# Start-up transposes and gain loading reworked, one attention step moved, and the last MLP product's PSUM layout split

A Trainium2 kernel in Tile, reviewed for correctness before it was run.

## The reference

~~~python
import jax, jax.numpy as jnp
from jax import lax
import numpy as np
D_MODEL = 1024
BATCH = 1
SEQ = 512
DEPTH = 2
ATT_HEADS = 8
ATT_KV_HEADS = 2
ATT_HEAD_DIM = 64
ATT_GROUP = ATT_HEADS // ATT_KV_HEADS
WINDOW = 128
ATT_BLOCK = 128
ROPE_DIM = ATT_HEAD_DIM // 4
ROPE_THETA = 500000.0
M_HEADS = 4
M_QK_DIM = 64
M_V_DIM = 128
M_CHUNK = 64
D_FF = 4 * D_MODEL
EPS = 1e-6
ATT_Q_W = ATT_HEADS * ATT_HEAD_DIM
ATT_KV_W = ATT_KV_HEADS * ATT_HEAD_DIM
M_QK_W = M_HEADS * M_QK_DIM
M_V_W = M_HEADS * M_V_DIM
IN_WIDTHS = (ATT_Q_W, ATT_KV_W, ATT_KV_W, M_QK_W, M_QK_W, M_V_W, M_V_W, 2 * M_HEADS, 2 * D_MODEL)
D_IN = sum(IN_WIDTHS)
kernel_name = "hybrid_swa_mlstm_gated_block"
def rmsnorm(x, gain):
    x32 = x.astype(jnp.float32)
    inv = lax.rsqrt(jnp.mean(x32 * x32, axis=-1, keepdims=True) + EPS)
    return (x32 * inv).astype(x.dtype) * gain
def rope_tables(seq_len):
    pos = jnp.arange(seq_len, dtype=jnp.float32)
    inv_freq = ROPE_THETA ** (-jnp.arange(0, ROPE_DIM, 2, dtype=jnp.float32) / ROPE_DIM)
    ang = pos[:, None] * inv_freq[None, :]
    return jnp.cos(ang), jnp.sin(ang)
def partial_rope(x, cos, sin):
    half = ROPE_DIM // 2
    x1 = x[..., :half].astype(jnp.float32)
    x2 = x[..., half:ROPE_DIM].astype(jnp.float32)
    c = cos[None, :, None, :]
    s = sin[None, :, None, :]
    return jnp.concatenate([(x1 * c - x2 * s).astype(x.dtype),
                            (x2 * c + x1 * s).astype(x.dtype),
                            x[..., ROPE_DIM:]], axis=-1)
def sliding_window_attention(q, k, v, sinks):
    B, S, _, hd = q.shape
    nb = S // ATT_BLOCK
    qb = q.reshape(B, nb, ATT_BLOCK, ATT_KV_HEADS, ATT_GROUP, hd)
    def with_prev(t):
        tb = t.reshape(B, nb, ATT_BLOCK, ATT_KV_HEADS, hd)
        prev = jnp.pad(tb, ((0, 0), (1, 0), (0, 0), (0, 0), (0, 0)))[:, :-1]
        return jnp.concatenate([prev, tb], axis=2)
    kb, vb = with_prev(k), with_prev(v)
    scores = jnp.einsum('bnqhgd,bnkhd->bnhgqk', qb, kb).astype(jnp.float32) * (hd ** -0.5)
    blk = jnp.arange(nb)[:, None, None]
    qpos = blk * ATT_BLOCK + jnp.arange(ATT_BLOCK)[None, :, None]
    kpos = (blk - 1) * ATT_BLOCK + jnp.arange(2 * ATT_BLOCK)[None, None, :]
    valid = (kpos >= 0) & (kpos <= qpos) & (qpos - kpos < WINDOW)
    scores = jnp.where(valid[None, :, None, None], scores, -jnp.inf)
    sink = sinks.astype(jnp.float32).reshape(ATT_KV_HEADS, ATT_GROUP)[None, None, :, :, None, None]
    m = jnp.maximum(jnp.max(scores, axis=-1, keepdims=True), sink)
    p = jnp.exp(scores - m)
    probs = (p / (jnp.sum(p, axis=-1, keepdims=True) + jnp.exp(sink - m))).astype(v.dtype)
    out = jnp.einsum('bnhgqk,bnkhd->bnqhgd', probs, vb)
    return out.reshape(B, S, ATT_HEADS * hd)
def mlstm_chunkwise(q, k, v, i_pre, f_pre):
    f32 = jnp.float32
    B, S, H, dk = q.shape
    dv = v.shape[-1]
    L = M_CHUNK
    nc = S // L
    def chunks(t):
        return t.astype(f32).reshape(B, nc, L, H, -1).transpose(0, 1, 3, 2, 4)
    q = chunks(q) * (dk ** -0.5)
    k = chunks(k)
    v = chunks(v)
    log_f = jax.nn.log_sigmoid(f_pre.astype(f32)).reshape(B, nc, L, H).transpose(0, 1, 3, 2)
    log_i = i_pre.astype(f32).reshape(B, nc, L, H).transpose(0, 1, 3, 2)
    b = jnp.cumsum(log_f, axis=-1)
    g = b[..., -1]
    w_end = g[..., None] - b + log_i
    m_loc = jnp.max(w_end, axis=-1)
    e = jnp.exp(w_end - m_loc[..., None])
    dC = jnp.einsum('bnhlv,bnhlk->bnhvk', v * e[..., None], k)
    dn = jnp.einsum('bnhl,bnhlk->bnhk', e, k)
    def step(carry, inp):
        C, n, m = carry
        dC_c, dn_c, g_c, m_loc_c = inp
        m_new = jnp.maximum(g_c + m, m_loc_c)
        a = jnp.exp(g_c + m - m_new)
        s = jnp.exp(m_loc_c - m_new)
        C_new = a[..., None, None] * C + s[..., None, None] * dC_c
        n_new = a[..., None] * n + s[..., None] * dn_c
        return (C_new, n_new, m_new), (C, n, m)
    init = (jnp.zeros((B, H, dv, dk), f32), jnp.zeros((B, H, dk), f32), jnp.zeros((B, H), f32))
    xs = (jnp.moveaxis(dC, 1, 0), jnp.moveaxis(dn, 1, 0), jnp.moveaxis(g, 1, 0), jnp.moveaxis(m_loc, 1, 0))
    _, (C_prev, n_prev, m_prev) = lax.scan(step, init, xs)
    C_prev = jnp.moveaxis(C_prev, 0, 1)
    n_prev = jnp.moveaxis(n_prev, 0, 1)
    m_prev = jnp.moveaxis(m_prev, 0, 1)
    causal = jnp.tril(jnp.ones((L, L), dtype=bool))
    log_d = jnp.where(causal, b[..., :, None] - b[..., None, :] + log_i[..., None, :], -jnp.inf)
    log_inter = b + m_prev[..., None]
    m_t = jnp.maximum(log_inter, jnp.max(log_d, axis=-1))
    w = jnp.exp(log_d - m_t[..., None]) * jnp.einsum('bnhlk,bnhsk->bnhls', q, k)
    a_inter = jnp.exp(log_inter - m_t)
    num = jnp.einsum('bnhls,bnhsv->bnhlv', w, v) + a_inter[..., None] * jnp.einsum('bnhvk,bnhlk->bnhlv', C_prev, q)
    den = jnp.sum(w, axis=-1) + a_inter * jnp.einsum('bnhk,bnhlk->bnhl', n_prev, q)
    h = num / jnp.maximum(jnp.abs(den), jnp.exp(-m_t))[..., None]
    return h.transpose(0, 1, 3, 2, 4).reshape(B, S, H, dv)
def hybrid_layer(x, cos, sin, norm_mix, w_in, att_q_norm, att_k_norm, att_sinks, m_gate_bias,
                 m_head_norm, w_att_branch, w_m_branch, w_out, norm_ffn, w_ff1, w_ff2):
    B, S, _ = x.shape
    h = rmsnorm(x, norm_mix)
    z = h @ w_in
    splits = [int(s) for s in np.cumsum(IN_WIDTHS)[:-1]]
    q_a, k_a, v_a, q_m, k_m, v_m, o_m, if_m, gates = jnp.split(z, splits, axis=-1)
    q_a = partial_rope(rmsnorm(q_a.reshape(B, S, ATT_HEADS, ATT_HEAD_DIM), att_q_norm), cos, sin)
    k_a = partial_rope(rmsnorm(k_a.reshape(B, S, ATT_KV_HEADS, ATT_HEAD_DIM), att_k_norm), cos, sin)
    v_a = v_a.reshape(B, S, ATT_KV_HEADS, ATT_HEAD_DIM)
    att = sliding_window_attention(q_a, k_a, v_a, att_sinks)
    i_pre, f_pre = jnp.split(if_m + m_gate_bias, 2, axis=-1)
    hm = mlstm_chunkwise(q_m.reshape(B, S, M_HEADS, M_QK_DIM),
                         k_m.reshape(B, S, M_HEADS, M_QK_DIM),
                         v_m.reshape(B, S, M_HEADS, M_V_DIM), i_pre, f_pre).astype(x.dtype)
    hm = rmsnorm(hm, m_head_norm.reshape(M_HEADS, M_V_DIM)).reshape(B, S, M_V_W)
    hm = hm * jax.nn.sigmoid(o_m)
    g_a, g_m = jnp.split(gates, 2, axis=-1)
    mixed = jax.nn.sigmoid(g_a) * (att @ w_att_branch) + jax.nn.sigmoid(g_m) * (hm @ w_m_branch)
    x = x + mixed @ w_out
    u = jax.nn.relu(rmsnorm(x, norm_ffn) @ w_ff1)
    return x + (u * u) @ w_ff2
def setup_inputs(seed: int = 0) -> dict:
    key = jax.random.key(seed)
    ks = jax.random.split(key, 16)
    nrm = jax.random.normal
    f32 = jnp.float32
    x = nrm(ks[0], (BATCH, SEQ, D_MODEL), f32)
    norm_mix = 1.0 + 0.02 * nrm(ks[1], (DEPTH, D_MODEL), f32)
    w_in = nrm(ks[2], (DEPTH, D_MODEL, D_IN), f32) * D_MODEL ** -0.5
    att_q_norm = 1.0 + 0.02 * nrm(ks[3], (DEPTH, ATT_HEAD_DIM), f32)
    att_k_norm = 1.0 + 0.02 * nrm(ks[4], (DEPTH, ATT_HEAD_DIM), f32)
    att_sinks = 0.5 * nrm(ks[5], (DEPTH, ATT_HEADS), f32)
    i_bias = -1.0 + 0.1 * nrm(ks[6], (DEPTH, M_HEADS), f32)
    f_bias = 3.0 + 0.5 * nrm(ks[7], (DEPTH, M_HEADS), f32)
    m_gate_bias = jnp.concatenate([i_bias, f_bias], axis=-1)
    m_head_norm = 1.0 + 0.02 * nrm(ks[8], (DEPTH, M_V_W), f32)
    w_att_branch = nrm(ks[9], (DEPTH, ATT_Q_W, D_MODEL), f32) * ATT_Q_W ** -0.5
    w_m_branch = nrm(ks[10], (DEPTH, M_V_W, D_MODEL), f32) * M_V_W ** -0.5
    w_out = nrm(ks[11], (DEPTH, D_MODEL, D_MODEL), f32) * D_MODEL ** -0.5
    norm_ffn = 1.0 + 0.02 * nrm(ks[12], (DEPTH, D_MODEL), f32)
    w_ff1 = nrm(ks[13], (DEPTH, D_MODEL, D_FF), f32) * D_MODEL ** -0.5
    w_ff2 = nrm(ks[14], (DEPTH, D_FF, D_MODEL), f32) * D_FF ** -0.5
    return {"x": x, "norm_mix": norm_mix, "w_in": w_in, "att_q_norm": att_q_norm,
            "att_k_norm": att_k_norm, "att_sinks": att_sinks, "m_gate_bias": m_gate_bias,
            "m_head_norm": m_head_norm, "w_att_branch": w_att_branch, "w_m_branch": w_m_branch,
            "w_out": w_out, "norm_ffn": norm_ffn, "w_ff1": w_ff1, "w_ff2": w_ff2}
def reference(x, norm_mix, w_in, att_q_norm, att_k_norm, att_sinks, m_gate_bias, m_head_norm,
              w_att_branch, w_m_branch, w_out, norm_ffn, w_ff1, w_ff2):
    cos, sin = rope_tables(x.shape[1])
    for layer in range(DEPTH):
        x = hybrid_layer(x, cos, sin, norm_mix[layer], w_in[layer], att_q_norm[layer],
                         att_k_norm[layer], att_sinks[layer], m_gate_bias[layer],
                         m_head_norm[layer], w_att_branch[layer], w_m_branch[layer],
                         w_out[layer], norm_ffn[layer], w_ff1[layer], w_ff2[layer])
    return x
_drawn_inputs = setup_inputs
def setup_inputs(seed=0):
    import zlib
    import numpy as np
    out = dict(_drawn_inputs(seed))
    spreads = {}
    factors = {'norm_mix': 3.077,
     'att_q_norm': 8.0,
     'att_k_norm': 8.0,
     'att_sinks': 33.714,
     'm_head_norm': 7.728}
    for name, (base, spread) in spreads.items():
        noise = np.random.default_rng([zlib.crc32(name.encode()), seed]).standard_normal(out[name].shape)
        drawn = base * np.exp(spread * noise) if base else spread * noise
        out[name] = __import__('jax').numpy.asarray(drawn.astype(out[name].dtype))
    for name, factor in factors.items():
        out[name] = (out[name] * factor).astype(out[name].dtype)
    return out
~~~

## The kernel before

This version passed the check below.

Parts that the change does not touch are left out, as marked.

~~~python
from contextlib import ExitStack
import concourse.bass as bass
import concourse.tile as tile
from concourse import mybir
from concourse._compat import with_exitstack
from concourse.masks import make_identity
F32 = mybir.dt.float32
F32R = mybir.dt.float32r
BF16 = mybir.dt.bfloat16
I32 = mybir.dt.int32
AF = mybir.ActivationFunctionType
ALU = mybir.AluOpType
AX = mybir.AxisListType
P = 128
T = 512
NB = T // P
D = 1024
KT = D // P
DFF = 4096
DEPTH = 2
EPS = 1e-6
HQ, HKV, HD = 8, 2, 64
MH, MQK, MV = 4, 64, 128
ROPE = 16
C_Q, C_K, C_V, C_QM, C_VM, C_OM, C_IF, C_G = 0, 512, 640, 768, 1280, 1792, 2304, 2312
NEG = -1.0e30
LN_EXP = "natural_log_exp_and_others"
@with_exitstack
def hybrid_kernel(ctx, tc, x, norm_mix, w_in, att_q_norm, att_k_norm, att_sinks, m_gate_bias,
# ... lines 30 to 43 left out
    const = ctx.enter_context(tc.tile_pool(name="const", bufs=1))
    small = ctx.enter_context(tc.tile_pool(name="small", bufs=3))
    inp = ctx.enter_context(tc.tile_pool(name="inp", bufs=2))
# ... lines 47 to 51 left out
    def pool(phase, name, bufs):
        now[name] = phase.enter_context(tc.tile_pool(name=name, bufs=bufs, reuse_waits="tile"))
        return now[name]
    def slot(dt=F32, shape=(P, T)):
        return now["act"].tile(list(shape), dt, tag="a", name=nm("a"))
    def temp(dt=F32):
        return now["tmp"].tile([P, T], dt, tag="t", name=nm("t"))
    def psum_pools(phase, aux_banks):
        for name, bufs in (("psum", 1), ("paux", aux_banks)):
            now[name] = phase.enter_context(tc.tile_pool(name=name, bufs=bufs, space=bass.MemoryType.PSUM,
                                                         reuse_waits="tile"))
    def bank():
        return now["psum"].tile([P, T], F32, tag="m", name=nm("mm"), bufs=5)
    def banks(which):
        return now["psum"].tile([P, 2, T], F32, tag=which, name=nm("mm"))
    def two_banks(which):
        if which == "f":
            return [now["psum"].tile([P, T], F32, tag=which + i, name=nm("mm")) for i in "ab"]
        both = banks(which)
        return [both[:, 0, :], both[:, 1, :]]
    def aux(shape=(P, T)):
        return now["paux"].tile(list(shape), F32, tag="aux", name=nm("aux"))
    def sm(shape, tag, bufs=None):
        return small.tile(list(shape), F32, tag=tag, name=nm(tag), bufs=bufs)
# ... lines 76 to 79 left out
    ident = const.tile([P, P], F32, name="ident")
    make_identity(nc, ident)
    ones_r = const.tile([P, P], F32R, name="ones")
    ones = f32(ones_r)
    gp.memset(ones, 1.0)
    tri_u = const.tile([P, P], F32, name="tri_u")
    tri_l = const.tile([P, P], F32, name="tri_l")
    gp.affine_select(out=tri_u, in_=ones, compare_op=ALU.is_ge, fill=0.0, base=0,
                     pattern=[[1, P]], channel_multiplier=-1)
    gp.affine_select(out=tri_l, in_=ones, compare_op=ALU.is_ge, fill=0.0, base=0,
                     pattern=[[-1, P]], channel_multiplier=1)
    neg = const.tile([MH, P], F32, name="neg")
    gp.memset(neg, NEG)
    grow = const.tile([24, P], F32, name="grow")
    gcol = const.tile([P, 40], F32, name="gcol")
    first_gains = []
    def gains(row, c0, held=False):
        n = row.shape[0]
        gps = aux([P, n])
        pe.transpose(gps, row, ident[:n, :n])
        if held:
            first_gains.append((gcol[:, c0:c0 + n], gps))
        else:
            ve.tensor_copy(gcol[:, c0:c0 + n], gps)
    def g_mix(l, k):
        return gcol[:, 8 * l + k:8 * l + k + 1]
    def g_ffn(l, k):
        return gcol[:, 16 + 8 * l + k:17 + 8 * l + k]
    def g_head(l, k):
        return gcol[:, 32 + 4 * l + k:33 + 4 * l + k]
    chunks, asked, lead, first_rest = [0], [None], [None], []
    def chunk(src, behind=()):
        with tc.high_priority():
            raw = now["wraw"].tile([P, T], F32, tag="w", name=nm("w"))
            off = 0
            for s in src:
                n = s.shape[1]
                if first_loads:
                    n0 = {0: 0, 1: 2}.get(chunks[0], len(first_loads) - 1)
                    with tc.issue_after(first_loads[n0].ins):
                        first_weights.append(nc.sync.dma_start(raw[:, off:off + n], s))
                    chunks[0] += 1
                    if chunks[0] == 8:
                        first_loads.clear()
                else:
                    asked[0] = nc.sync.dma_start(raw[:, off:off + n], s)
                off += n
        with tc.high_priority(lead[0]):
            wh = now["wsp"].tile([P, T], F32R, tag="wh", name=nm("wh"))
            wl = now["wsp"].tile([P, T], F32R, tag="wl", name=nm("wl"))
            n = chunks[0] - 1 if first_loads else KT
            if n == 0 and first_rest:
                made = ve.tensor_copy(wh[:, :off], raw[:, :off])
                for then in (lambda: ve.tensor_tensor(wl[:, :off], raw[:, :off], f32(wh[:, :off]), op=ALU.subtract),
                             first_rest.pop(), lambda: ve.tensor_copy(*first_gains.pop())):
                    with tc.issue_after(made.ins):
                        made = then()
                return wh, wl
            with ExitStack() as order:
                for i in behind:
                    order.enter_context(tc.issue_after(i.ins))
                if n < KT:
                    order.enter_context(tc.issue_after(norm0.hi[max(n - 1, 0)].ins))
                    order.enter_context(tc.issue_after(norm0.lo[max(n - 1, 0)].ins))
                sc.activation(wh[:, :off], raw[:, :off], AF.Copy)
                ve.tensor_tensor(wl[:, :off], raw[:, :off], f32(wh[:, :off]), op=ALU.subtract)
        return wh, wl
    last_split = [None, None]
    def split(src, scale=None, get=lambda: slot(F32R)):
        h, lo = get(), get()
        if scale is None:
            last_split[0] = sc.activation(h, src, AF.Copy)
            last_split[1] = ve.tensor_tensor(lo, src, f32(h), op=ALU.subtract)
        else:
            last_split[0] = sc.activation(h, src, AF.Copy, scale=scale)
            last_split[1] = ve.scalar_tensor_tensor(lo, src, scale, f32(h), op0=ALU.mult, op1=ALU.subtract)
        return h, lo
    def mm3(ps, sh, sl, mh, ml, first, last, **kw):
        one = pe.matmul(ps, sh, mh, start=first, stop=False, **kw)
        pe.matmul(ps, sh, ml, start=False, stop=False, **kw)
        pe.matmul(ps, sl, mh, start=False, stop=last, **kw)
        return one
    def group_steps(acts, srcs, evac, width, mm, order=None, behind=(), terms=0):
        order = order or list(range(len(acts)))
        ps, w = [], []
        def step(k, m):
# ... lines 166 to 182 left out
    def feat_steps(acts, srcs, evac, behind=()):
        def mm(ps, c, w, a, first, last):
            mm3(ps, w[0][:, c], w[1][:, c], a[0], a[1], first, last)
        return group_steps(acts, srcs, evac, T, mm, behind=behind)
    def tok_steps(acts, srcs, evac, width=T, order=None, terms=0):
        def mm(ps, c, w, a, first, last=None):
            if last is None:
                pe.matmul(ps[:, :width], a[first == 2][:, c], w[first == 1][:, :width], start=not first, stop=False)
# ... lines 191 to 203 left out
    def rsqrt(dst, v, tag):
        shape = list(v.shape)
        t = sm(shape, tag + "t")
        sc.activation(t, v, AF.Ln)
        sc.activation(dst, t, AF.Exp, scale=-0.5)
        t2 = sm(shape, tag + "u")
        ve.tensor_tensor(t2, dst, dst, op=ALU.mult)
# ... lines 211 to 213 left out
    class Norm:
        def __init__(self, gain):
            self.gain, self.acts, self.hi, self.lo = gain, [None] * KT, {}, {}
            self.groups = {}
            self.ss = sm([P, NB, 2], "nss", 2)
        def squares(self, j):
            for b in range(NB):
                with tc.issue_after(last_split[0].ins):
                    sc.activation(junk, xtok[b // 2][j][:, b % 2, :], AF.Square, accum_out=self.ss[:, b, j:j + 1])
        def transposes(self, k):
            ps = aux()
            for b in range(NB):
                pe.transpose(ps[:, b * P:(b + 1) * P], xtok[b // 2][k // 4][:, b % 2, (k % 4) * P:(k % 4 + 1) * P], ident)
            return ps
        def turn(self, k, ps=None):
            ps = ps or self.transposes(k)
            j = k // 4
            if j not in self.groups:
                self.groups[j] = [inp.tile([P, 4, T], F32R, tag=t, name=nm("i")) for t in ("ih", "il")]
            parts = iter(g[:, k % 4, :] for g in self.groups[j])
            self.acts[k] = split(ps, self.gain(k), get=lambda: next(parts))
            self.hi[k], self.lo[k] = last_split
        def turn_first(self, ps):
            self.groups[0] = [inp.tile([P, 4, T], F32R, tag=t, name=nm("i")) for t in ("ih", "il")]
            h, lo = self.acts[0] = [g[:, 0, :] for g in self.groups[0]]
            self.hi[0] = last_split[0] = sc.activation(h, ps, AF.Copy, scale=self.gain(0))
            def rest():
                self.lo[0] = last_split[1] = made = ve.scalar_tensor_tensor(lo, ps, self.gain(0), f32(h), op0=ALU.mult,
                                                                            op1=ALU.subtract)
                return made
            first_rest.append(rest)
        def steps(self, j, at, by, turn=None):
            turn = turn or self.turn
            return ([(at + by * k, lambda k=k: turn(4 * j + k)) for k in range(4)]
                    + [(at + 4 * by, lambda: self.squares(j))])
        def columns(self):
            v = sm([P, NB], "nv")
# ... lines 251 to 255 left out
        def along(self):
            with tc.high_priority():
                high = small.tile([P, NB], F32R, tag="nch", name=nm("nch"), bufs=1)
                low = sm([P, NB], "ncl", 1)
                ve.tensor_copy(high, self.col)
                ve.tensor_tensor(low, self.col, f32(high), op=ALU.subtract)
                dgs = [temp(F32R), temp(F32R)]
                for dg, c in zip(dgs, (f32(high), low)):
                    for b in range(NB):
                        ve.tensor_scalar(dg[:, b * P:(b + 1) * P], ident, c[:, b:b + 1], None, op0=ALU.mult)
                pb = aux()
                with tc.issue_after(latest[0].ins):
                    for i, dg in enumerate(dgs):
                        pe.matmul(pb, ones_r, dg, start=i == 0, stop=i == 1)
                row = temp()
                sc.activation(row, pb, AF.Copy)
            return row
    junk = const.tile([P, T], BF16, name="junk")
    xtok = [[const.tile([P, 2, T], F32, name=f"x{t}_{j}") for j in range(2)] for t in range(2)]
    gain0 = small.tile([P, 2], F32, tag="gain0", name=nm("gain0"), bufs=1)
# ... lines 276 to 281 left out
    def load_x(k, n, t, by):
        c = (k % 4) * P
        first_loads.append(by.dma_start(
            xtok[t][k // 4][:, :, c:c + n * P],
            x[0, 2 * t * P:2 * (t + 1) * P, k * P:(k + n) * P].rearrange("(i p) n -> p i n", p=P)))
    with tc.high_priority():
        load_x(0, 1, 0, nc.sync)
        load_x(0, 1, 1, nc.scalar)
        nc.scalar.dma_start(gain0, norm_mix[0, 0:2 * P].rearrange("(k p) -> p k", p=P))
        nc.scalar.dma_start(grow[0:16, :], norm_mix.rearrange("l (k p) -> (l k) p", p=P))
        load_x(1, 1, 0, nc.sync)
        load_x(1, 1, 1, nc.scalar)
        with tc.issue_after(first_loads[-1].ins):
            sc.preload_act_table_set(LN_EXP)
        for t in range(2):
            load_x(2, 2, t, nc.sync)
        idle = aux()
        for n in (2, 2, 2):
            pe.matmul(idle[:, :n * P], ones, ones.unsqueeze(1).to_broadcast([P, n, P]), start=True, stop=True)
        with tc.issue_after(latest[0].ins):
            x0 = norm.transposes(0)
        with tc.issue_after(latest[0].ins):
            gains(grow[0:16, :], 0, True)
        with tc.issue_after(latest[0].ins):
            for _ in range(3):
                pe.matmul(idle[:, :P], ones, ones, start=True, stop=True)
        norm.turn_first(x0)
    there = small.tile([1, 1], F32, tag="there", name=nm("there"), bufs=1)
    there_ = gp.tensor_copy(there, xtok[1][0][0:1, 1, 3 * P:3 * P + 1])
    wait_x = ExitStack()
    wait_x.enter_context(tc.issue_after(there_.ins))
    cosx = const.tile([P, NB, ROPE], F32, name="cosx")
    sinx = const.tile([P, NB, ROPE], F32, name="sinx")
    nc.gpsimd.dma_start(cosx, rope_cos.rearrange("(b p) r -> p b r", p=P))
    nc.gpsimd.dma_start(sinx, rope_sin.rearrange("(b p) r -> p b r", p=P))
    gq = const.tile([P, DEPTH, ROPE], F32, name="gq")
    gk = const.tile([P, DEPTH, ROPE], F32, name="gk")
    sinks = const.tile([P, DEPTH, HQ], F32, name="sinks")
    gbias = const.tile([P, DEPTH, 2 * MH], F32, name="gbias")
# ... lines 321 to 324 left out
    for n, (g, src, by) in enumerate(((gq, att_q_norm, HD ** -0.5), (gk, att_k_norm, 1.0))):
        ct = const.tile([P, DEPTH, NB, ROPE], F32, name=f"ct{n}")
        st = const.tile([P, DEPTH, NB, ROPE], F32, name=f"st{n}")
        for t, x_, c, gc in ((ct, cosx, slice(0, 16), slice(0, 16)), (st, sinx, slice(0, 8), slice(8, 16)),
                             (st, sinx, slice(8, 16), slice(0, 8))):
            shape = [P, DEPTH, NB, c.stop - c.start]
            gp.tensor_tensor(t[:, :, :, c], x_[:, :, c].unsqueeze(1).to_broadcast(shape),
                             g[:, :, gc].unsqueeze(2).to_broadcast(shape), op=ALU.mult)
        tabs.append((ct, st))
        gc = const.tile([P, DEPTH], F32, name=f"gc{n}")
# ... lines 335 to 340 left out
    nsinks = const.tile([P, DEPTH, HQ], F32, name="nsinks")
# ... lines 342 to 345 left out
    def mixer(l, norm, late, order, phase):
        W = w_in[l]
# ... lines 348 to 352 left out
        mid = pool(phase, "mid", 1)
        def wcols(c0, n):
            return lambda k: [W[k * P:(k + 1) * P, c0:c0 + n]]
        acts = norm.acts
        q_tok = [slot() for _ in range(NB)]
        kvi = mid.tile([P, NB, 264], F32, tag="kvi", name=nm("kvi"))
# ... lines 359 to 422 left out
        sel = mid.tile([P, MH, P], F32R, tag="sel", name=nm("sel"))
# ... lines 424 to 428 left out
        cm2 = mid.tile([P, T], F32R, tag="cm2", name=nm("cm2"))
# ... lines 430 to 453 left out
        kT = mid.tile([P, 2, HKV, (NB + 1) * P], F32R, tag="mid10", name=nm("kT"))
        kTh, kTl = kT[:, 0], kT[:, 1]
        ve.memset(f32(kT[:, :, :, 0:P]), 0.0)
        v2 = mid.tile([P, 2, NB - 1, HKV, 2, HD], F32R, tag="mid6", name=nm("v2"))
# ... lines 458 to 476 left out
        wide = [prods.tile([P, 4, T], F32, tag="p0", name=nm("p"))]
        turned = prods.tile([P, 2, 2, T], F32R, tag="p1", name=nm("tq"))
# ... lines 479 to 632 left out
        def gate_steps(g, last=False):
            sg = []
            def ev(m, ps):
                if g == 1 and not m:
                    wide.append(prods.tile([P, 4, T], F32, tag="p1", name=nm("p")))
# ... lines 638 to 646 left out
        H = 2 * P
# ... lines 648 to 656 left out
        def parts_of(r):
            with tc.high_priority():
                wh, wl = (now["wsp"].tile([P, T], F32R, tag=t, name=nm(t)) for t in ("wh", "wl"))
# ... lines 660 to 683 left out
        def sum_parts(key, src):
            sums[key] = [split(src[:, 2 * p:2 * p + 2, :],
                               get=lambda: now["tmp"].tile([P, 2, H], F32R, tag="t", name=nm("t"))) for p in range(2)]
        def sums1():
            a, b = (mid.tile([P, 4, H], F32, tag=t, name=nm("sc")) for t in ("mid6", "kvi"))
# ... lines 689 to 706 left out
        def value(t, i, ps, first):
            if not vm:
                vm.append(mid.tile([P, NB, MH, MV + 1], F32, tag="mid10", name=nm("vm")))
# ... lines 710 to 724 left out
        def gates_o():
            for b in range(NB):
                sc.activation(so[b], so[b], AF.Tanh, scale=half[:, b:b + 1])
        plan = {2: ("f", (0, 1), [(output, 0, True)]), 5: ("y", None, [(value, 1, True)]),
                1: ("x", (0, 0), [(output, 0, False)]), 3: ("y", None, [(value, 0, True)]),
                6: ("x", None, [(value, 0, False)]), 7: ("x", None, [(value, 1, False), (output, 1, True)]),
                4: ("f", (1, 1), [(output, 1, False)])}
        held, ready = {}, {}
        by_weights = [(k, i) for k in range(4) for i in range(2)]
        by_tokens = [(2 * h + k, i) for h in range(2) for i in range(2) for k in range(2)]
        def vo_step(n, k, i):
            which, at, outs = plan[n]
            fresh = n in (5, 1, 2, 4) and k == 0
            if fresh and i == 0:
                held[which] = [bank(), bank()]
            if i == 0:
                ready[k] = weight(n, k)
            wh, wl = ready[k]
            if at:
                c = slice(H * at[0] + i * P, H * at[0] + (i + 1) * P)
                ah, al = (a[:, c] for a in acts[4 * at[1] + k])
            else:
                ah, al = (a[:, k % 2, i * P:(i + 1) * P] for a in sums[n][k // 2])
            mm3(held[which][i], ah, al, wh, wl, fresh, False, skip_group_check=True)
            if k == 3:
                with tc.high_priority():
                    for f, t, first in outs:
                        f(t, i, held[which][i], first)
        def vo_steps(*ns):
            return [(0.25, lambda n=n, k=k, i=i: vo_step(n, k, i))
                    for n in ns for k, i in (by_tokens if n in (6, 7) else by_weights)]
        units = [(b, kv) for b in range(NB) for kv in range(HKV)]
        side = [(0, lambda: k_vec(0)), (0, lambda: q_vec(0)), (0, lambda: k_vec(1)), (0, lambda: q_vec(1)),
                (7 - 1.25, lambda: k_tr(0)), (7 - 1.75, lambda: q_tr(0))]
        for i, (b, kv) in enumerate(units):
            at = 7 + 1.65 * i + (0.25 if b == NB - 1 else 0)
            turn_at = at + 3.45 + (0.25 if i == 4 else 0)
            side += [(at, lambda b=b, kv=kv: att_scores(b, kv, 0)),
                     (at + 1.25, lambda b=b, kv=kv: att_scores(b, kv, 1)),
                     (at + 1.25, lambda b=b, kv=kv: att_softmax(b, kv)),
                     (turn_at, lambda b=b, kv=kv: att_probs(b, kv)),
                     (turn_at + 2.2, lambda b=b, kv=kv: att_out(b, kv))]
            if kv == 0 and b + 1 < NB:
                if b + 2 < NB:
                    side += [(at + 1, lambda b=b: k_vec(b + 2)), (at + 1, lambda b=b: q_vec(b + 2))]
                side += [(at + 2 * 1.65 - 1.75, lambda b=b: k_tr(b + 1)), (at + 2 * 1.65 - 2.15, lambda b=b: q_tr(b + 1))]
        side += [(8.45, gating0), (25.5, gating1), (30.5, gating2), (35.5, gating3)]
        side += [(at, lambda m=m, i=i: qk_split(m, i))
                 for at, m, i in ((37.0, 0, 0), (38.0, 2, 0), (39.5, 0, 1), (41.0, 2, 1),
                                  (43.5, 1, 0), (45.0, 3, 0), (46.5, 1, 1), (48.0, 3, 1))]
        side.append((15.45, last_splits))
# ... lines 776 to 781 left out
        def m_decay(h):
            pb = aux()
            pe.matmul(pb, sel[:, h, :], cm2, start=True, stop=True)
            cmbs[h] = temp()
            sc.activation(cmbs[h], pb, AF.Copy)
        def m_weights(h, s):
            cmb = cmbs[h]
            n = (NB - s) * P
            e = wts[h, s] = temp()
            ve.tensor_scalar(e[:, 0:P], cmb[:, s * P:(s + 1) * P], bias[:, s, s, h:h + 1], None, op0=ALU.max)
            sc.activation(e[:, 0:P], e[:, 0:P], AF.Exp, scale=-1.0, bias=bias[:, s, s, h:h + 1])
            for t in range(s + 1, NB):
                eb = e[:, (t - s) * P:(t - s + 1) * P]
# ... lines 795 to 876 left out
        def sum3():
            a = scratch["a"] = mid.tile([P, 4, H], F32, tag="kvi", name=nm("sc"))
# ... lines 879 to 882 left out
        def sum1(p):
            if p == 0:
                scratch["b"] = mid.tile([P, 4, H], F32, tag="mid6", name=nm("sc"))
# ... lines 886 to 893 left out
        def ready_m(g, k, get=temp):
            raw = now["wraw"].tile([P, T], F32, tag="w", name=nm("w"))
# ... lines 896 to 902 left out
        def fetch_a(p):
            if not qa:
                qa.append(mid.tile([P, 4, T], F32, tag="mid10", name=nm("qa")))
            with tc.issue_after(asked[0].ins):
                nc.sync.dma_start(qa[0][:, 2 * p:2 * p + 2, :], of_out(0, 0, 2 * p, 2))
        def sum_a(p, i, j):
            with tc.high_priority():
                gp.dma_start(qa[0][:, 2 * p:2 * p + 2, :], of_out(i, j, 2 * p, 2), accum_op=ALU.add)
        def fetch(to, i, j, k):
            to[k] = temp()
            with tc.issue_after(asked[0].ins):
                nc.sync.dma_start(to[k], of_out(i, j, k)[:, 0, :])
        def boxed(n, k, c=1):
            if k == 0:
                box[n] = [inp.tile([P, 4, T], F32R, tag=t, name=nm("i")) for t in ("ih", "il")]
# ... lines 918 to 925 left out
        def ready_w(n, k):
# ... lines 927 to 931 left out
            else:
                tags = iter(("wh", "wl"))
                def get():
                    t = next(tags)
                    return now["wsp"].tile([P, T], F32R, tag=t, name=nm(t))
# ... lines 937 to 972 left out
        def onto_later(t, j, i, ps):
            with tc.high_priority():
                stage = mid.tile([P, T], F32, tag=("sel", "cm2")[i], name=nm("st"))
# ... lines 976 to 1012 left out
    def mlp(l, norm, phase):
# ... lines 1014 to 1022 left out
        H = 2 * P
# ... lines 1024 to 1031 left out
        nnorm = None if final else Norm(lambda k: g_mix(l + 1, k))
        def two_parts(src, hi, lo):
            last_high[0] = sc.activation(hi, src, AF.Copy)
            last_rest[0] = ve.tensor_tensor(lo, src, f32(hi), op=ALU.subtract)
# ... lines 1036 to 1040 left out
        def w_split(r):
            with tc.high_priority():
                return two_parts(r, *(spl.tile(list(r.shape), F32R, tag=t, name=nm(t)) for t in ("wh", "wl")))
        def u_split(t):
            with tc.high_priority():
                both = two_parts(t, *(uspl.tile([P, 4, H], F32R, tag=t_, name=nm(t_)) for t_ in ("uh", "ul")))
# ... lines 1047 to 1049 left out
        def raw(shape):
            n = idle_raws.pop(0)
            r = raws[n].tile(list(shape), F32, tag=f"r{n}", name=nm("raw"))
            raw_place[id(r)] = (n, r)
# ... lines 1054 to 1060 left out
        def drop(*gone):
            for r in gone:
                idle_raws.append(raw_place.pop(id(r))[0])
        def plus(d, p, q, op=ALU.add):
            with tc.high_priority():
                ve.tensor_tensor(d, p, q, op=op)
        def neither(d, p, q):
            with tc.high_priority():
                ve.scalar_tensor_tensor(d, p, -1.0, q, op0=ALU.mult, op1=ALU.subtract)
        def gain(t, j, ps, done=False, last=False):
            with tc.high_priority():
                for i in range(2):
                    b = 2 * t + i
                    xh = xtok[t][j][:, i, :]
                    for c in ((0, H), (H, T)) if done and last and b == NB - 1 else ((0, T),):
                        cc = slice(*c)
                        ve.scalar_tensor_tensor(xh[:, cc], ps[i][:, cc], ms[j][:, b:b + 1], xh[:, cc],
                                                op0=ALU.mult, op1=ALU.add)
                        if done and final:
                            (nc.scalar if c[0] else nc.sync).dma_start(
                                out[0, b * P:(b + 1) * P, j * T + c[0]:j * T + c[1]], xh[:, cc])
        class Slot:
            def __init__(self, prep, run, done=lambda: None, acts_=None):
                self.prep, self.run, self.done, self.acts_ = prep, run, done, acts_
        def quad(j, t):
            return [g[:, :, H * t:H * (t + 1)] for g in norm.groups[j]]
        t_parts, scratch = {}, {}
        def t_new(n):
            return [comb.tile([P, 4, H], F32R, tag=f"{n}{p}", name=nm(n)) for p in "hl"]
        whole = []
        def turn_whole(k):
            ps = norm.transposes(k)
            if not whole:
                whole[:] = [quads.tile([P, 4, H], F32, tag="q5", name=nm("x")),
                            uspl.tile([P, 4, H], F32, tag="uh", name=nm("x"))]
                scratch["b"] = quads.tile([P, 4, H], F32, tag="s", name=nm("x"))
            one = whole[k % 2][:, k, :]
            with tc.high_priority():
                sc.activation(one, ps[:, H:T], AF.Copy, scale=norm.gain(k))
                norm.turn(k, ps)
                ve.scalar_tensor_tensor(scratch["b"][:, k, :], ps[:, :H], norm.gain(k), one,
                                        op0=ALU.mult, op1=ALU.subtract)
        def x22():
            h22, l22 = [f32(a) for a in quad(1, 1)]
            scratch["a"] = uspl.tile([P, 4, H], F32, tag="ul", name=nm("x"))
# ... lines 1106 to 1138 left out
        def first_slots(part, new, places={}, behind=None):
            a11, a12, a22, s, c = ([None] * 2 for _ in range(5))
            def src(h, i, j):
                c0 = 1024 * part + T * i + H * h
                return w_ff1[l, T * j:T * (j + 1), c0:c0 + H].rearrange("(k p) n -> p k n", p=P)
            def load(to, h, i, j):
                with tc.high_priority():
                    to[h] = raw([P, 4, H])
                    ask(to[h], src(h, i, j))
            def more(to, h, i, j):
                with tc.high_priority():
                    return gp.dma_start(to[h], src(h, i, j), accum_op=ALU.add)
# ... lines 1151 to 1160 left out
            def w5(h):
                def then():
                    more(s, h, 0, 0)
                    load(c, h, 0, 0)
# ... lines 1165 to 1175 left out
            if part == 0:
# ... lines 1177 to 1182 left out
                def w6(h):
                    with tc.issue_after(begun[-1 if h else 1].ins):
                        plus(s[h], s[h], a11[h])
                    def then():
                        late_sums.append(more(s, h, 0, 1))
                        if h:
# ... lines 1189 to 1193 left out
            ys = []
            def product_(n, y, fresh, w, moving, done, each=None):
                ws = []
                def prep(h):
# ... lines 1198 to 1229 left out
            def to_sbuf(key, y, func, scale):
                new[key] = quads.tile([P, 4, H], F32, tag=buf[part][key], name=nm("u"))
                with tc.high_priority():
                    for dst, ps in halves_of(new[key], y):
                        sc.activation(dst, ps, func, **({} if scale is None else {"scale": scale}))
                    if func is AF.Relu:
                        sc.activation(new[key], new[key], AF.Square)
            def first_read(key, y, scale=None):
                to_sbuf(key, y, AF.Copy, scale)
            def only_read(key, y, scale=None):
                to_sbuf(key, y, AF.Relu, scale)
            def then_read(key, y, op):
# ... lines 1242 to 1254 left out
            def first_half(key, h):
                if not h:
                    new[key] = quads.tile([P, 4, H], F32, tag=buf[part][key], name=nm("u"))
# ... lines 1258 to 1277 left out
            def only_half(key, h, scale):
                if not h:
                    new[key] = quads.tile([P, 4, H], F32, tag=buf[part][key], name=nm("u"))
                with tc.high_priority():
                    dst, ps = half_of(key, h)
                    sc.activation(dst, ps, AF.Relu, scale=scale)
                    if h:
                        sc.activation(new[key], new[key], AF.Square)
# ... lines 1286 to 1293 left out
            return begin, {
                1: product_(1, False, True, w1, lambda: quad(0, 0), done1),
                2: product_(2, True, not seeded, w2, lambda: quad(1, 0), done2),
                5: product_(5, True, True, w5, lambda: t_parts[1], lambda: first_read((1, 1), True, -1.0)),
                6: product_(6, False, False, w6, lambda: t_parts[2], *end6),
                7: product_(7, False, False, w7, lambda: t_parts[3], *end7),
                4: product_(4, False, False, w4, lambda: t_parts[4], *end4),
                3: product_(3, True, False, w3, lambda: quad(1, 1), lambda: then_read((1, 0), True, ALU.add)),
            }
        def product(which, fresh, w, sources, gains, seeds=None):
            ws, a = [], []
            def prep(h):
                r, then, *gone = w(h)
                with ExitStack() as order_:
                    while first_gate:
                        order_.enter_context(tc.issue_after(first_gate.pop().ins))
                    ws.append(w_split(r))
                then()
                drop(*gone)
            def run(h):
                if h == 0 and fresh:
                    pairs[which] = [aux(), aux()] if which == "aux" else two_banks(which)
                ps, (hi, lo), (ah, al) = pairs[which], ws[h], a[0]
                at = [(kt, i) for kt in range(2 * h, 2 * h + 2) for i in range(2)]
                for kt, i in sorted(at, key=lambda e: e[1]) if h else at:
                    c = slice(i * P, (i + 1) * P)
                    mm3(ps[i], ah[:, kt, c], al[:, kt, c], hi[:, kt % 2, :], lo[:, kt % 2, :],
                        fresh and kt == 0, False, skip_group_check=True)
            def done():
                for t, j, d in gains:
                    gain(t, j, pairs[which], d, which == "aux")
                if seeds:
                    pairs[seeds] = two_banks(seeds)
                    with tc.high_priority():
                        for i in range(2):
                            sc.activation(pairs[seeds][i], pairs[which][i], AF.Copy)
            return Slot(prep, run, done, lambda: a.append(u_split(sources())))
        pairs = {}
        def second_slots(part, u):
            ss = []
            end, alone = part == 3, part == 0
            qa, qb, qc, b12 = ([None] * 2 for _ in range(4))
            def src(h, i, j):
                r0 = 1024 * part + (4 * i + 2 * h) * P
                return w_ff2[l, r0:r0 + 2 * P, j * T:(j + 1) * T].rearrange("(k p) n -> p k n", p=P)
            def load(to, h, i, j):
                with tc.high_priority():
                    to[h] = raw([P, 2, T])
                    ask(to[h], src(h, i, j))
            def more(to, h, i, j):
                with tc.high_priority():
                    gp.dma_start(to[h], src(h, i, j), accum_op=ALU.add)
            q1, q3 = ([None] * 2 for _ in range(2)) if end else (qa, qb)
            def ahead(h):
# ... lines 1348 to 1379 left out
            def s1():
                ss.append(quads.tile([P, 4, H], F32, tag="s", name=nm("s")))
# ... lines 1382 to 1413 left out
        us = [{key: quads.tile([P, 4, H], F32, tag=t, name=nm("u")) for key, t in buf[0].items()}, {}, {}, {}]
# ... lines 1415 to 1431 left out
        def prepare(n):
            while preps and len(halves) - len(preps) < n:
                if len(halves) - len(preps) in early:
                    early[len(halves) - len(preps)]()
                s, h = preps.pop(0)
                s.prep(h)
        steps = []
        for i, (s, h) in enumerate(halves):
            def go(i=i, s=s, h=h):
                prepare(i + 4 - (i in (5, 12)))
                if not h and i // 2 + 1 < len(slots) and slots[i // 2 + 1].acts_:
                    slots[i // 2 + 1].acts_()
                    if i == 6:
# ... lines 1445 to 1447 left out
                if h:
                    s.done()
                if i in extra:
                    extra[i]()
            last = i >= len(halves) - 2
            steps.append((1.0 if last else 0.0, go))
        def squares():
            with tc.issue_after(sums_made[3][0].ins):
# ... lines 1456 to 1461 left out
    def late_gains():
        gains(grow, 16)
        ve.tensor_scalar(gcol[:, 32:40], gcol[:, 32:40], 0.25, None, op0=ALU.mult)
    def turn_behind(norm, k):
        with tc.issue_after(latest[0].ins):
            norm.turn(k)
    late = ([(max(0.25, k - 0.85), lambda k=k: turn_behind(norm, k)) for k in range(1, KT)]
            + [(3.0, lambda: load_late(4)), (4.0, lambda: load_late(6))]
            + [(6.5, late_gains)]
            + [(3.0 + 2.2 * j, lambda j=j: norm.squares(j)) for j in range(2)])
    order = None
    for l in range(DEPTH):
        with start if l == 0 else ExitStack() as phase:
            if l > 0:
                psum_pools(phase, 3)
            norm = mixer(l, norm, late, order, phase)
        with ExitStack() as phase:
            psum_pools(phase, 2)
            norm = mlp(l, norm, phase)
        late = []
        if norm:
            late = [(0.5 + 0.5 * k, lambda k=k, norm=norm: turn_behind(norm, 6 + k)) for k in range(2)]
            late += [(1.25, lambda norm=norm: norm.squares(1))]
            late += norm.steps(0, 1.5, 0.5, lambda k, norm=norm: turn_behind(norm, k))
        order = [4, 5, 6, 7, 0, 1, 2, 3]
_INS = ['x', 'norm_mix', 'w_in', 'att_q_norm', 'att_k_norm', 'att_sinks', 'm_gate_bias', 'm_head_norm',
        'w_att_branch', 'w_m_branch', 'w_out', 'norm_ffn', 'w_ff1', 'w_ff2']
_OUTS = [((1, T, D), 'float32')]
# ... lines 1490 to 1497 left out
def kernel(**inputs):
# ... lines 1499 to 1507 left out
    for name, a in given.items():
        arrays[f"in_{name}_dram"] = a
        args.append(nc.dram_tensor(f"in_{name}_dram", a.shape, _mybir.dt.from_np(a.dtype), kind="ExternalInput").ap())
    for i, (shape, dtype) in enumerate(_OUTS):
        dt = _mybir.dt.from_np(_np.dtype(dtype))
        args.append(nc.dram_tensor(f"out_{i}_dram", shape, dt, kind="ExternalOutput").ap())
# ... lines 1514 to 1518 left out
~~~

## The change

The change trims latency at both ends of the two-layer kernel. At the start, the first transposed activation block goes into two half-width PSUM tiles, so each half can be scaled as soon as its tokens arrive, and the transpose of the `norm_mix` gains moves behind the first products with its own tile `grow0`. At the end, the second row block of the last MLP product is computed as two 256-column halves in separate PSUM banks, so one half can be added to `x` and stored while the other is still multiplying. One attention step, unit 4's probabilities, is placed a quarter step later.

~~~diff
--- before.py
+++ after.py
@@ -90,18 +90,15 @@
                      pattern=[[-1, P]], channel_multiplier=1)
     neg = const.tile([MH, P], F32, name="neg")
     gp.memset(neg, NEG)
     grow = const.tile([24, P], F32, name="grow")
+    grow0 = const.tile([16, P], F32, name="grow0")
     gcol = const.tile([P, 40], F32, name="gcol")
-    first_gains = []
-    def gains(row, c0, held=False):
+    def gains(row, c0):
         n = row.shape[0]
         gps = aux([P, n])
         pe.transpose(gps, row, ident[:n, :n])
-        if held:
-            first_gains.append((gcol[:, c0:c0 + n], gps))
-        else:
-            ve.tensor_copy(gcol[:, c0:c0 + n], gps)
+        ve.tensor_copy(gcol[:, c0:c0 + n], gps)
     def g_mix(l, k):
         return gcol[:, 8 * l + k:8 * l + k + 1]
     def g_ffn(l, k):
         return gcol[:, 16 + 8 * l + k:17 + 8 * l + k]
@@ -128,13 +125,13 @@
             wh = now["wsp"].tile([P, T], F32R, tag="wh", name=nm("wh"))
             wl = now["wsp"].tile([P, T], F32R, tag="wl", name=nm("wl"))
             n = chunks[0] - 1 if first_loads else KT
             if n == 0 and first_rest:
-                made = ve.tensor_copy(wh[:, :off], raw[:, :off])
-                for then in (lambda: ve.tensor_tensor(wl[:, :off], raw[:, :off], f32(wh[:, :off]), op=ALU.subtract),
-                             first_rest.pop(), lambda: ve.tensor_copy(*first_gains.pop())):
-                    with tc.issue_after(made.ins):
-                        made = then()
+                high = ve.tensor_copy(wh[:, :off], raw[:, :off])
+                with tc.issue_after(high.ins):
+                    low = ve.tensor_tensor(wl[:, :off], raw[:, :off], f32(wh[:, :off]), op=ALU.subtract)
+                with tc.issue_after(low.ins):
+                    first_rest.pop()()
                 return wh, wl
             with ExitStack() as order:
                 for i in behind:
                     order.enter_context(tc.issue_after(i.ins))
@@ -232,16 +229,18 @@
                 self.groups[j] = [inp.tile([P, 4, T], F32R, tag=t, name=nm("i")) for t in ("ih", "il")]
             parts = iter(g[:, k % 4, :] for g in self.groups[j])
             self.acts[k] = split(ps, self.gain(k), get=lambda: next(parts))
             self.hi[k], self.lo[k] = last_split
-        def turn_first(self, ps):
+        def turn_first(self, halves):
             self.groups[0] = [inp.tile([P, 4, T], F32R, tag=t, name=nm("i")) for t in ("ih", "il")]
             h, lo = self.acts[0] = [g[:, 0, :] for g in self.groups[0]]
-            self.hi[0] = last_split[0] = sc.activation(h, ps, AF.Copy, scale=self.gain(0))
+            cs = [slice(2 * P * t, 2 * P * (t + 1)) for t in range(2)]
+            for c, ps in zip(cs, halves):
+                self.hi[0] = last_split[0] = sc.activation(h[:, c], ps, AF.Copy, scale=self.gain(0))
             def rest():
-                self.lo[0] = last_split[1] = made = ve.scalar_tensor_tensor(lo, ps, self.gain(0), f32(h), op0=ALU.mult,
-                                                                            op1=ALU.subtract)
-                return made
+                for c, ps in zip(cs, halves):
+                    self.lo[0] = last_split[1] = ve.scalar_tensor_tensor(lo[:, c], ps, self.gain(0), f32(h[:, c]),
+                                                                         op0=ALU.mult, op1=ALU.subtract)
             first_rest.append(rest)
         def steps(self, j, at, by, turn=None):
             turn = turn or self.turn
             return ([(at + by * k, lambda k=k: turn(4 * j + k)) for k in range(4)]
@@ -287,9 +286,9 @@
     with tc.high_priority():
         load_x(0, 1, 0, nc.sync)
         load_x(0, 1, 1, nc.scalar)
         nc.scalar.dma_start(gain0, norm_mix[0, 0:2 * P].rearrange("(k p) -> p k", p=P))
-        nc.scalar.dma_start(grow[0:16, :], norm_mix.rearrange("l (k p) -> (l k) p", p=P))
+        nc.scalar.dma_start(grow0, norm_mix.rearrange("l (k p) -> (l k) p", p=P))
         load_x(1, 1, 0, nc.sync)
         load_x(1, 1, 1, nc.scalar)
         with tc.issue_after(first_loads[-1].ins):
             sc.preload_act_table_set(LN_EXP)
@@ -298,11 +297,11 @@
         idle = aux()
         for n in (2, 2, 2):
             pe.matmul(idle[:, :n * P], ones, ones.unsqueeze(1).to_broadcast([P, n, P]), start=True, stop=True)
         with tc.issue_after(latest[0].ins):
-            x0 = norm.transposes(0)
-        with tc.issue_after(latest[0].ins):
-            gains(grow[0:16, :], 0, True)
+            x0 = [aux((P, 2 * P)) for _ in range(2)]
+            for b in range(NB):
+                pe.transpose(x0[b // 2][:, b % 2 * P:(b % 2 + 1) * P], xtok[b // 2][0][:, b % 2, 0:P], ident)
         with tc.issue_after(latest[0].ins):
             for _ in range(3):
                 pe.matmul(idle[:, :P], ones, ones, start=True, stop=True)
         norm.turn_first(x0)
@@ -757,9 +756,9 @@
         side = [(0, lambda: k_vec(0)), (0, lambda: q_vec(0)), (0, lambda: k_vec(1)), (0, lambda: q_vec(1)),
                 (7 - 1.25, lambda: k_tr(0)), (7 - 1.75, lambda: q_tr(0))]
         for i, (b, kv) in enumerate(units):
             at = 7 + 1.65 * i + (0.25 if b == NB - 1 else 0)
-            turn_at = at + 3.45 + (0.25 if i == 4 else 0)
+            turn_at = at + 3.45 + (0.5 if i == 4 else 0)
             side += [(at, lambda b=b, kv=kv: att_scores(b, kv, 0)),
                      (at + 1.25, lambda b=b, kv=kv: att_scores(b, kv, 1)),
                      (at + 1.25, lambda b=b, kv=kv: att_softmax(b, kv)),
                      (turn_at, lambda b=b, kv=kv: att_probs(b, kv)),
@@ -1066,17 +1065,18 @@
                 ve.tensor_tensor(d, p, q, op=op)
         def neither(d, p, q):
             with tc.high_priority():
                 ve.scalar_tensor_tensor(d, p, -1.0, q, op0=ALU.mult, op1=ALU.subtract)
-        def gain(t, j, ps, done=False, last=False):
+        def gain(t, j, ps, done=False):
             with tc.high_priority():
                 for i in range(2):
                     b = 2 * t + i
                     xh = xtok[t][j][:, i, :]
-                    for c in ((0, H), (H, T)) if done and last and b == NB - 1 else ((0, T),):
+                    halved = isinstance(ps[i], list)
+                    for c in ((0, H), (H, T)) if halved else ((0, T),):
                         cc = slice(*c)
-                        ve.scalar_tensor_tensor(xh[:, cc], ps[i][:, cc], ms[j][:, b:b + 1], xh[:, cc],
-                                                op0=ALU.mult, op1=ALU.add)
+                        ve.scalar_tensor_tensor(xh[:, cc], ps[i][c[0] // H] if halved else ps[i], ms[j][:, b:b + 1],
+                                                xh[:, cc], op0=ALU.mult, op1=ALU.add)
                         if done and final:
                             (nc.scalar if c[0] else nc.sync).dma_start(
                                 out[0, b * P:(b + 1) * P, j * T + c[0]:j * T + c[1]], xh[:, cc])
         class Slot:
@@ -1311,18 +1311,21 @@
                 then()
                 drop(*gone)
             def run(h):
                 if h == 0 and fresh:
-                    pairs[which] = [aux(), aux()] if which == "aux" else two_banks(which)
+                    pairs[which] = ([aux(), [aux((P, H)), banks("y")[:, 0, :H]]] if which == "aux"
+                                    else two_banks(which))
                 ps, (hi, lo), (ah, al) = pairs[which], ws[h], a[0]
-                at = [(kt, i) for kt in range(2 * h, 2 * h + 2) for i in range(2)]
-                for kt, i in sorted(at, key=lambda e: e[1]) if h else at:
+                at = [(kt, i, n) for kt in range(2 * h, 2 * h + 2) for i in range(2)
+                      for n in range(2 if isinstance(ps[i], list) else 1)]
+                for kt, i, n in sorted(at, key=lambda e: e[1:]) if h else at:
                     c = slice(i * P, (i + 1) * P)
-                    mm3(ps[i], ah[:, kt, c], al[:, kt, c], hi[:, kt % 2, :], lo[:, kt % 2, :],
+                    to, cols = (ps[i][n], slice(H * n, H * (n + 1))) if isinstance(ps[i], list) else (ps[i], slice(T))
+                    mm3(to, ah[:, kt, c], al[:, kt, c], hi[:, kt % 2, cols], lo[:, kt % 2, cols],
                         fresh and kt == 0, False, skip_group_check=True)
             def done():
                 for t, j, d in gains:
-                    gain(t, j, pairs[which], d, which == "aux")
+                    gain(t, j, pairs[which], d)
                 if seeds:
                     pairs[seeds] = two_banks(seeds)
                     with tc.high_priority():
                         for i in range(2):
@@ -1464,9 +1467,12 @@
         ve.tensor_scalar(gcol[:, 32:40], gcol[:, 32:40], 0.25, None, op0=ALU.mult)
     def turn_behind(norm, k):
         with tc.issue_after(latest[0].ins):
             norm.turn(k)
-    late = ([(max(0.25, k - 0.85), lambda k=k: turn_behind(norm, k)) for k in range(1, KT)]
+    def gains_behind():
+        with tc.issue_after(latest[0].ins):
+            gains(grow0, 0)
+    late = ([(0.6, gains_behind)] + [(max(0.25, k - 0.85), lambda k=k: turn_behind(norm, k)) for k in range(1, KT)]
             + [(3.0, lambda: load_late(4)), (4.0, lambda: load_late(6))]
             + [(6.5, late_gains)]
             + [(3.0 + 2.2 * j, lambda j=j: norm.squares(j)) for j in range(2)])
     order = None
~~~

## The check

The check is the build for the chip, then a run in the instruction-level simulator with its race detector on. The run must end, and the outputs must be finite and agree with the reference within bounds. The ways it can end:

A. it passes
B. a data race: two accesses to the same memory (SBUF, PSUM or DRAM) that nothing orders, a PSUM bank conflict among them
C. a semaphore race: a wait that different increments can meet, or an increment or clear that is not ordered with a wait and can change what the wait sees
D. deadlock or hang: instructions wait on each other for ever, whether the build finds the cycle, the simulator stops, or the run times out
E. NaN or inf turns up in an output or on the way
F. wrong values: finite, but they differ from the reference by more than the check allows
G. a read of memory that was never written or still holds another tile's data, or an access out of bounds
H. the build refuses the kernel: no space, an operand or instruction that the hardware rules do not allow, or a check of the builder such as low-precision accumulation
I. the chip stops the program with an error

## The review, before the run

**The `y` bank borrowed by the last product (least trusted).** `pairs["aux"]` is now `[aux(), [aux((P, H)), banks("y")[:, 0, :H]]]`.
- In the MLP the banks are `fa`, `fb`, two for `x`, two for `y` and two for `aux`, which makes 8. No tag is added, so no space is added.
- The new `y` tile takes its slot at its first write, at `kt=0, i=1, n=1`. It must wait for the readers of the old `y`.
- In `go`, a slot's run is followed by `if h: s.done()` before the next slot. Earlier `y` products and their gains therefore precede this run if the `aux` product comes last.
- The slot list is not shown. The removed test `done and last and b == NB-1`, fed by `which == "aux"`, marks it as the last product. If it were used mid-stream with `y` still accumulating, the gains could form a cycle. That is the remaining deadlock risk.

**Accumulation bits.** `fresh and kt == 0` gives each of the three targets its own start. The targets are in three different banks, because PSUM tiles are padded to a bank. The Trainium skill's PSUM page says a starting matmul clears bits over a whole bank per quadrant. Two halves in one bank would have clashed; here they do not.
- For `h=1`, sorting by `(i, n)` keeps `kt` 2 then 3 for each target.
- Moving columns `slice(H*n, H*(n+1))` match the output width of 256.

**`gain`.** `ps[1]` is a list only for the `aux` pair; `two_banks` yields tiles or access patterns. `c[0] // H` gives 0 and 1. Both halves of `xh` are updated and stored, at columns `j*T+c[0]` to `j*T+c[1]`. The unsplit case passes the whole 512 columns. `aux` still takes two slots in the same order.

**First block.** `x0[b // 2][:, b % 2 * P:(b % 2 + 1) * P]` receives blocks 0,1 and 2,3. `cs` is columns 0:256 and 256:512, so the layout equals the old single tile.
- `rest` reads the same halves and `f32(h[:, c])`. `hi[0]` and `lo[0]` end as the second half's instructions, which come last on their engines, so later `issue_after` edges hold.
- `rest` no longer returns an instruction. The new code in `chunk` does not use its result, and `first_gains` has no visible user left.

**Aux slots at start.** The old order was idle, `x0`, gains. The new order is idle, `x0[0]`, `x0[1]`, which are three tiles again. Turn 1 takes the slot of `idle`, freed after its last matmul. The gains tile takes an `x0` slot, freed by `first_rest.pop()()` in the first chunk. Nothing in that chunk waits for the gains.

**Gains order.** `gains_behind` sits at 0.6. Turn 1 is at 0.25 and should use `gain0`, which has two columns. Turn 2, the first to need `gcol`, is at 1.15. The old `late` list was already out of time order (6.15, then 3.0), so the merge must sort by time. `gcol[:, 0:16]` is thus written before it is read. The edge in `issue_after(latest[0].ins)` applies only to PE work, so the DVE copy is free.

**`grow0`.** It is a `[16, P]` tile with the same DMA source. It removes a write-after-read on `grow`, which `late_gains` reads over all 24 rows. It costs 512 bytes per partition. The SBUF total is not shown, so a small space risk remains.

**Attention shift.** Unit 4's probabilities move from 17.3 to 17.55 and its output from 19.5 to 19.75. Neighbouring side events are at 17.15 and 17.6, and at 18.8 and 20.05. The order among side steps is unchanged. Only the interleaving with the main products moves, and Tile tracks those dependencies.

**Numerics.** Each output element sees the same three-term products in the same order.

A 0.82, B 0.02, C 0.01, D 0.05, E 0.01, F 0.03, G 0.02, H 0.03, I 0.01.
Forecast: A

## The result

The version passed the check.

## An earlier try

An earlier version of this change gave wrong values:

~~~text
output 0 (1, 512, 1024): relative error 1.097e+00 (under 2e-2 is asked for); farthest at (0, 458, 1001): 8.523836135864258 for -20.056427001953125
~~~

From that version to this one:

~~~diff
--- before.py
+++ after.py
@@ -85,18 +85,19 @@
     tri_u = const.tile([P, P], F32, name="tri_u")
     tri_l = const.tile([P, P], F32, name="tri_l")
     gp.affine_select(out=tri_u, in_=ones, compare_op=ALU.is_ge, fill=0.0, base=0,
                      pattern=[[1, P]], channel_multiplier=-1)
     gp.affine_select(out=tri_l, in_=ones, compare_op=ALU.is_ge, fill=0.0, base=0,
                      pattern=[[-1, P]], channel_multiplier=1)
     neg = const.tile([MH, P], F32, name="neg")
     gp.memset(neg, NEG)
     grow = const.tile([24, P], F32, name="grow")
+    grow0 = const.tile([16, P], F32, name="grow0")
     gcol = const.tile([P, 40], F32, name="gcol")
     def gains(row, c0):
         n = row.shape[0]
         gps = aux([P, n])
         pe.transpose(gps, row, ident[:n, :n])
         ve.tensor_copy(gcol[:, c0:c0 + n], gps)
     def g_mix(l, k):
         return gcol[:, 8 * l + k:8 * l + k + 1]
     def g_ffn(l, k):
@@ -280,19 +281,19 @@
     def load_x(k, n, t, by):
         c = (k % 4) * P
         first_loads.append(by.dma_start(
             xtok[t][k // 4][:, :, c:c + n * P],
             x[0, 2 * t * P:2 * (t + 1) * P, k * P:(k + n) * P].rearrange("(i p) n -> p i n", p=P)))
     with tc.high_priority():
         load_x(0, 1, 0, nc.sync)
         load_x(0, 1, 1, nc.scalar)
         nc.scalar.dma_start(gain0, norm_mix[0, 0:2 * P].rearrange("(k p) -> p k", p=P))
-        nc.scalar.dma_start(grow[0:16, :], norm_mix.rearrange("l (k p) -> (l k) p", p=P))
+        nc.scalar.dma_start(grow0, norm_mix.rearrange("l (k p) -> (l k) p", p=P))
         load_x(1, 1, 0, nc.sync)
         load_x(1, 1, 1, nc.scalar)
         with tc.issue_after(first_loads[-1].ins):
             sc.preload_act_table_set(LN_EXP)
         for t in range(2):
             load_x(2, 2, t, nc.sync)
         idle = aux()
         for n in (2, 2, 2):
             pe.matmul(idle[:, :n * P], ones, ones.unsqueeze(1).to_broadcast([P, n, P]), start=True, stop=True)
@@ -1463,19 +1464,19 @@
         return nnorm
     def late_gains():
         gains(grow, 16)
         ve.tensor_scalar(gcol[:, 32:40], gcol[:, 32:40], 0.25, None, op0=ALU.mult)
     def turn_behind(norm, k):
         with tc.issue_after(latest[0].ins):
             norm.turn(k)
     def gains_behind():
         with tc.issue_after(latest[0].ins):
-            gains(grow[0:16, :], 0)
+            gains(grow0, 0)
     late = ([(0.6, gains_behind)] + [(max(0.25, k - 0.85), lambda k=k: turn_behind(norm, k)) for k in range(1, KT)]
             + [(3.0, lambda: load_late(4)), (4.0, lambda: load_late(6))]
             + [(6.5, late_gains)]
             + [(3.0 + 2.2 * j, lambda j=j: norm.squares(j)) for j in range(2)])
     order = None
     for l in range(DEPTH):
         with start if l == 0 else ExitStack() as phase:
             if l > 0:
                 psum_pools(phase, 3)
~~~

## Why

**Gain rows: the place that broke in the earlier try.** The earlier try read `gains(grow[0:16, :], 0)` from `gains_behind`. It gave wrong values, with relative error 1.097 against 2e-2. The diff from that version to this one changes only three things: the tile `grow0`, the destination of its DMA, and the argument `gains(grow0, 0)`. The fault therefore lay in the source of the gains transpose. That diff does not change the PSUM halves, the reordered first split or the attention shift.

The mechanism is inferred from the shown code.
- `late_gains` calls `gains(grow, 16)`, which transposes all 24 rows into columns 16 to 39. `g_ffn` reads 16 of those columns and `g_head` reads 8.
- Rows 0 to 15 of `grow` were first loaded from `norm_mix`, so they must be loaded again in between.
- In the version before the change, the transpose was written in the start-up block, ahead of that reload. Tile then held the reload back until the read was done.
- `gains_behind` runs as a step of the mixer, later in program order. If the reload is written earlier, Tile orders the transpose after it. The transpose then reads other gains into `gcol[:, 0:16]`, finite and fully ordered.

That would explain wrong values with no race report. `norm_mix` is scaled by 3.077 in the inputs and `norm_ffn` is not, which fits a large error. With `grow0`, no later load shares the bytes. The line that reloads `grow` is left out, so its exact place is not settled.

**When `gcol` is written.** `gains_behind` is at 0.6. Turn 1 is at 0.25 and turn 2 at 1.15. The list also names the gains first, so either sorting rule puts the write ahead of turn 2. Turns 0 and 1 need two columns, the width of `gain0`. Placing the step past 1.15 would let turn 2 be traced before the write, a read of unwritten columns (not run).

**Last product.** `[aux(), [aux((P, H)), banks("y")[:, 0, :H]]]` gives three targets in three banks. Each gets its own start from `fresh and kt == 0`. Had the two halves shared one bank, the second start would have cleared the first half's written bits. The first half's next matmul would then have overwritten its `kt = 0` sum, as the Trainium skill's PSUM page describes (not run). `hi[:, kt % 2, cols]` and `ps[i][c[0] // H]` use the same split at 256. The `y` slot is taken at its first write, after the readers of the older `y`; the build and the simulator found no cycle.

**First block.** `x0[b // 2][:, b % 2 * P:(b % 2 + 1) * P]` places blocks 0,1 and 2,3, and `cs` cuts `h` and `lo` at the same column 256. Tile orders each split after its transposes. Swapping the halves would have permuted tokens (not run).

**Attention shift.** Moving unit 4's probabilities from 17.3 to 17.55, and with them its output from 19.5 to 19.75, changes only where those steps are interleaved; the arithmetic is the same.

The evidence does not show whether any of these edits saves time.

## On a chip

No run on a chip is shown, and neither is any timing. By the Trainium skill's PSUM page, two engines must not touch one bank and quadrant at once; the code keeps the two last halves in separate banks, so VectorE can read one while TensorE writes the other, but only the simulator has exercised that ordering.

## The review in hindsight

The forecast was right. The steps that carried it were the bank count ("The targets are in three different banks") and the timing of the gains ("Turn 2, the first to need `gcol`, is at 1.15").

There is one omission. The review said of `grow0`: "It removes a write-after-read on `grow`", and then weighed only its 512 bytes per partition. That treats the new tile as a scheduling nicety. Once the transpose moved into `gains_behind`, the tile was needed for correctness. With `grow` kept as the source the values were wrong, as the earlier try shows; the inferred reason is that the read came after the reload in program order and returned the wrong gains.

The clue was visible. `gains(grow, 16)` reads all 24 rows for other gains, while in the version before the change rows 0 to 15 first hold `norm_mix`, so there the tile is filled twice. Asking on which side of the second fill the moved read falls would have shown that correctness may depend on the new tile; in the version reviewed, which has that tile, the hazard is already gone. The line of the second fill is left out, so its exact position could not have been checked.

## What to carry to other kernels

When a read of a tile is moved later in the code, look for every write to that tile between the old and the new place. Automatic dependency tracking keeps conflicting accesses to a tile in the order in which the code writes them, so a read moved past a refill is ordered after it and returns the new contents, with no race reported. Two mends to weigh are a tile of its own for the moved read, filled by the original load, and moving the refill behind the read; check space and every later reader for either.
